# Seventh precomputed expert pair, and the choice transposes and gate exponentials moved into the tail of the precompute loop

A Trainium2 kernel in raw Bass, reviewed for correctness before it was run.

## The reference

~~~python
import math
import jax, jax.numpy as jnp
from jax import lax
import numpy as np
D_MODEL = 1024
BATCH = 1
SEQ = 1024
DEPTH = 1
CHUNK = 64
POOL_WIDTH = 512
POOL_WINDOWS = (2, 4, 8, 16)
POOL_GROUPS = len(POOL_WINDOWS)
POOL_GROUP_DIM = POOL_WIDTH // POOL_GROUPS
HEAD_DIM = 64
N_Q_HEADS = 8
N_KV_HEADS = 2
GQA_GROUP = N_Q_HEADS // N_KV_HEADS
WINDOW = 128
WINDOW_CHUNKS = WINDOW // CHUNK
ROPE_THETA = 500000.0
ROT_DIM = HEAD_DIM // 4
Q_WIDTH = N_Q_HEADS * HEAD_DIM
KV_WIDTH = N_KV_HEADS * HEAD_DIM
IN_WIDTH = POOL_WIDTH + Q_WIDTH + 2 * KV_WIDTH + 2 * D_MODEL
SPLITS = (POOL_WIDTH,
          POOL_WIDTH + Q_WIDTH,
          POOL_WIDTH + Q_WIDTH + KV_WIDTH,
          POOL_WIDTH + Q_WIDTH + 2 * KV_WIDTH,
          POOL_WIDTH + Q_WIDTH + 2 * KV_WIDTH + D_MODEL)
PEER_HEADS = 8
PEER_QDIM = 256
PEER_HALF = PEER_QDIM // 2
N_KEYS = 128
N_EXPERTS = N_KEYS * N_KEYS
PEER_TOPK = 16
PEER_BLOCK = 128
EPS = 1e-6
kernel_name = "chunk_causal_pool_swa_peer_hybrid"
def rms_norm(x, g):
    xf = x.astype(jnp.float32)
    r = lax.rsqrt(jnp.mean(xf * xf, axis=-1, keepdims=True) + EPS)
    return (xf * r * g.astype(jnp.float32)).astype(x.dtype)
def rope_tables(seq):
    pos = jnp.arange(seq, dtype=jnp.float32)
    inv = ROPE_THETA ** (-jnp.arange(0, ROT_DIM, 2, dtype=jnp.float32) / ROT_DIM)
    ang = pos[:, None] * inv[None, :]
    return jnp.cos(ang)[:, None, :], jnp.sin(ang)[:, None, :]
def apply_partial_rope(t, cos, sin):
    tf = t.astype(jnp.float32)
    half = ROT_DIM // 2
    r1, r2, rest = tf[..., :half], tf[..., half:ROT_DIM], tf[..., ROT_DIM:]
    out = jnp.concatenate([r1 * cos - r2 * sin, r2 * cos + r1 * sin, rest], axis=-1)
    return out.astype(t.dtype)
def pool_mixer(p, w_grp, scale):
    B, S, _ = p.shape
    pf = p.astype(jnp.float32)
    cs = jnp.concatenate([jnp.zeros((B, 1, POOL_WIDTH), jnp.float32),
                          jnp.cumsum(pf, axis=1)], axis=1)
    t = jnp.arange(S)
    outs = []
    for g, w in enumerate(POOL_WINDOWS):
        sl = slice(g * POOL_GROUP_DIM, (g + 1) * POOL_GROUP_DIM)
        c = cs[..., sl]
        lo = jnp.maximum(t + 1 - w, 0)
        cnt = (t + 1 - lo).astype(jnp.float32)[None, :, None]
        mean = (c[:, t + 1] - c[:, lo]) / cnt
        pooled = (mean - pf[..., sl]).astype(p.dtype)
        outs.append(jnp.einsum('bsc,cd->bsd', pooled, w_grp[g]))
    return jnp.concatenate(outs, axis=-1) * scale
def window_attention(q, k, v, sinks):
    B, S = q.shape[:2]
    n_c = S // CHUNK
    qc = q.reshape(B, n_c, CHUNK, N_KV_HEADS, GQA_GROUP, HEAD_DIM)
    kc = k.reshape(B, n_c, CHUNK, N_KV_HEADS, HEAD_DIM)
    vc = v.reshape(B, n_c, CHUNK, N_KV_HEADS, HEAD_DIM)
    pad = ((0, 0), (1, 0), (0, 0), (0, 0), (0, 0))
    kb = jnp.concatenate([jnp.pad(kc[:, :-1], pad), kc], axis=2)
    vb = jnp.concatenate([jnp.pad(vc[:, :-1], pad), vc], axis=2)
    scores = jnp.einsum('bcqhgd,bckhd->bchgqk', qc, kb).astype(jnp.float32)
    scores = scores * (1.0 / math.sqrt(HEAD_DIM))
    key_slot = jnp.arange(WINDOW_CHUNKS * CHUNK)
    valid = (key_slot[None, :] >= CHUNK) | (jnp.arange(n_c)[:, None] > 0)
    scores = jnp.where(valid[None, :, None, None, None, :], scores, -1e30)
    sink = sinks.astype(jnp.float32).reshape(N_KV_HEADS, GQA_GROUP)
    sink = jnp.broadcast_to(sink[None, None, :, :, None, None], scores.shape[:-1] + (1,))
    probs = jax.nn.softmax(jnp.concatenate([scores, sink], axis=-1), axis=-1)[..., :-1]
    out = jnp.einsum('bchgqk,bckhd->bcqhgd', probs.astype(v.dtype), vb)
    return out.reshape(B, S, Q_WIDTH)
def peer_layer(h, w_q, keys_1, keys_2, expert_down, expert_up):
    B, S, D = h.shape
    T = B * S
    ht = h.reshape(T, D)
    q = (ht @ w_q).reshape(T, PEER_HEADS, PEER_QDIM)
    s1 = jnp.einsum('thd,kd->thk', q[..., :PEER_HALF], keys_1).astype(jnp.float32)
    s2 = jnp.einsum('thd,kd->thk', q[..., PEER_HALF:], keys_2).astype(jnp.float32)
    v1, i1 = lax.top_k(s1, PEER_TOPK)
    v2, i2 = lax.top_k(s2, PEER_TOPK)
    cand = (v1[..., :, None] + v2[..., None, :]).reshape(T, PEER_HEADS, PEER_TOPK * PEER_TOPK)
    vals, ci = lax.top_k(cand, PEER_TOPK)
    e_idx = (jnp.take_along_axis(i1, ci // PEER_TOPK, axis=-1) * N_KEYS
             + jnp.take_along_axis(i2, ci % PEER_TOPK, axis=-1))
    gates = jax.nn.softmax(vals, axis=-1)
    n_blk = T // PEER_BLOCK
    def block(args):
        hb, eb, gb = args
        u = jnp.take(expert_down, eb, axis=0)
        act = jax.nn.gelu(jnp.einsum('td,thkd->thk', hb, u).astype(jnp.float32))
        wv = (gb * act).astype(expert_up.dtype)
        vv = jnp.take(expert_up, eb, axis=0)
        return jnp.einsum('thk,thkd->td', wv, vv)
    y = lax.map(block, (ht.reshape(n_blk, PEER_BLOCK, D),
                        e_idx.reshape(n_blk, PEER_BLOCK, PEER_HEADS, PEER_TOPK),
                        gates.reshape(n_blk, PEER_BLOCK, PEER_HEADS, PEER_TOPK)))
    return y.reshape(B, S, D).astype(h.dtype)
def setup_inputs(seed: int = 0) -> dict:
    key = jax.random.key(seed)
    ks = jax.random.split(key, 17)
    f32 = jnp.float32
    n = lambda k, shape: jax.random.normal(k, shape, f32)
    return {
        "x": n(ks[0], (BATCH, SEQ, D_MODEL)),
        "g_mix": 1.0 + 0.02 * n(ks[1], (DEPTH, D_MODEL)),
        "w_in": n(ks[2], (DEPTH, D_MODEL, IN_WIDTH)) * D_MODEL ** -0.5,
        "w_pool_grp": n(ks[3], (DEPTH, POOL_GROUPS, POOL_GROUP_DIM, POOL_GROUP_DIM)) * POOL_GROUP_DIM ** -0.5,
        "pool_scale": 1.0 + 0.02 * n(ks[4], (DEPTH, POOL_WIDTH)),
        "attn_sinks": 0.5 * n(ks[5], (DEPTH, N_Q_HEADS)),
        "w_branch_pool": n(ks[6], (DEPTH, POOL_WIDTH, D_MODEL)) * POOL_WIDTH ** -0.5,
        "w_branch_attn": n(ks[7], (DEPTH, Q_WIDTH, D_MODEL)) * Q_WIDTH ** -0.5,
        "w_out": n(ks[8], (DEPTH, D_MODEL, D_MODEL)) * D_MODEL ** -0.5,
        "g_ffn": 1.0 + 0.02 * n(ks[9], (DEPTH, D_MODEL)),
        "w_peer_q": n(ks[10], (DEPTH, D_MODEL, PEER_HEADS * PEER_QDIM)) * D_MODEL ** -0.5,
        "peer_keys_1": n(ks[11], (DEPTH, N_KEYS, PEER_HALF)) * PEER_HALF ** -0.5,
        "peer_keys_2": n(ks[12], (DEPTH, N_KEYS, PEER_HALF)) * PEER_HALF ** -0.5,
        "expert_down": n(ks[13], (DEPTH, N_EXPERTS, D_MODEL)) * D_MODEL ** -0.5,
        "expert_up": n(ks[14], (DEPTH, N_EXPERTS, D_MODEL)) * PEER_HEADS ** -0.5,
        "g_final": 1.0 + 0.02 * n(ks[15], (D_MODEL,)),
    }
def reference(x, g_mix, w_in, w_pool_grp, pool_scale, attn_sinks, w_branch_pool,
              w_branch_attn, w_out, g_ffn, w_peer_q, peer_keys_1, peer_keys_2,
              expert_down, expert_up, g_final):
    B, S, _ = x.shape
    cos, sin = rope_tables(S)
    for l in range(DEPTH):
        h = rms_norm(x, g_mix[l])
        z = h @ w_in[l]
        p, q, k, v, gate_pool, gate_attn = jnp.split(z, SPLITS, axis=-1)
        q = apply_partial_rope(q.reshape(B, S, N_Q_HEADS, HEAD_DIM), cos, sin)
        k = apply_partial_rope(k.reshape(B, S, N_KV_HEADS, HEAD_DIM), cos, sin)
        v = v.reshape(B, S, N_KV_HEADS, HEAD_DIM)
        y_pool = pool_mixer(p, w_pool_grp[l], pool_scale[l]) @ w_branch_pool[l]
        y_attn = window_attention(q, k, v, attn_sinks[l]) @ w_branch_attn[l]
        merged = jax.nn.sigmoid(gate_pool) * y_pool + jax.nn.sigmoid(gate_attn) * y_attn
        x = x + merged @ w_out[l]
        x = x + peer_layer(rms_norm(x, g_ffn[l]), w_peer_q[l], peer_keys_1[l],
                           peer_keys_2[l], expert_down[l], expert_up[l])
    return rms_norm(x, g_final)
_drawn_inputs = setup_inputs
def setup_inputs(seed=0):
    import zlib
    import numpy as np
    out = dict(_drawn_inputs(seed))
    spreads = {}
    factors = {'g_mix': 2.83, 'pool_scale': 9.47, 'attn_sinks': 64.0, 'g_final': 23.536, 'g_ffn': 22.391}
    for name, (base, spread) in spreads.items():
        noise = np.random.default_rng([zlib.crc32(name.encode()), seed]).standard_normal(out[name].shape)
        drawn = base * np.exp(spread * noise) if base else spread * noise
        out[name] = __import__('jax').numpy.asarray(drawn.astype(out[name].dtype))
    for name, factor in factors.items():
        out[name] = (out[name] * factor).astype(out[name].dtype)
    return out
~~~

## The kernel before

This version passed the check below.

Parts that the change does not touch are left out, as marked.

~~~python
from contextlib import ExitStack
import concourse.bass as bass
from concourse import mybir
import numpy as np
P = 128
D = 1024
KD = D // P
T = 1024
TG = 512
NG = T // TG
TT = TG // P
NBLK = T // P
POOL_W = 512
NPOOL = 4
PAD = 16
NH = 8
HD = 64
CH = 64
WK = CH + P
PH = 8
NK = 128
NPAIR = NK // 2
TOPK = 16
NSEL = PH * TOPK
EPS = 1e-6
DB = 3
ND = NBLK - DB
DT = ND * P
LEAD = (TT - DB) * P
DENSE = [*range(TT, NBLK), *range(DB, TT)]
SPLIT = ((0, 2), (2, ND))
HALF_ROW = TOPK // 2
NCAND = TOPK + (HALF_ROW - 1) * HALF_ROW + HALF_ROW
NEG_BIG = -3.4028234e38
NBANK = 8
RING = 3
F32 = mybir.dt.float32
F32R = mybir.dt.float32r
U32 = mybir.dt.uint32
I32 = mybir.dt.int32
ALU = mybir.AluOpType
ACT = mybir.ActivationFunctionType
AX = mybir.AxisListType
TILES = ([("p", j) for j in range(NPOOL)] + [("k",), ("v",)] + [("q", j) for j in range(4)]
         + [("gp", 0), ("ga", 0), ("gp", 1), ("ga", 1), ("b", 0), ("b", 1)]
         + [(n, m) for m in range(2, KD) for n in ("gp", "ga", "b")]
         + [("out", k) for k in range(KD)] + [("pq", n) for n in range(2 * PH)])
NTILE = len(TILES)
TILE = {tile: i for i, tile in enumerate(TILES)}
C_IDENT = 0
C_PERM = C_IDENT + P
C_IOTA = C_PERM + P
NCONST = C_IOTA + P
NMASK = P + 4 * WK
V_GMIX, V_GFFN, V_PSCALE = 0, KD, 2 * KD
V_SINK = V_PSCALE + NPOOL
NVEC = V_SINK + NH
R_COS, R_SIN, R_CNT = 0, TG, 2 * TG
NROPE = R_CNT + NPOOL * PAD
PRE = list(range(4, NPAIR, 10))
NPRE = 2 * len(PRE)
LAST = NG * NTILE + NPRE
EARLY = [("gp", 0), ("ga", 0), ("gp", 1), ("ga", 1)]
EARLY_BEHIND = {0: EARLY[2], 2: EARLY[3]}
LATE = {0: 4, 2: 5, 4: 6, 6: 7}
FIRST_LATE = min(LATE.values())
LOOKUPS = {1: (4, 0), 2: (4, 1), 3: (5, 0), 4: (5, 1), 5: (6, 0), 6: (6, 1), 7: (7, 0)}
def mixer_jobs():
    jobs = [("xT", k) for k in range(KD)]
    jobs += [("p", j) for j in range(NPOOL)] + [("k",), ("v",), ("rot", 0)]
    for j in range(4):
        jobs += [("q", j)]
        if j == 0:
            jobs += [("vT",)]
        if j:
            jobs += [("rot", j)]
    jobs += [("rot", 4), EARLY[0]]
    jobs += [("sc", t, i) for t in range(2) for i in range(4)] + [EARLY[1]]
    for t in range(TT):
        jobs += [("pT", t, i) for i in range(4)] + [("grp", t), ("pv", t)]
        if t + 2 < TT:
            jobs += [("sc", t + 2, i) for i in range(4)]
        if t in EARLY_BEHIND:
            jobs += [EARLY_BEHIND[t]]
    for m in range(KD):
        jobs += [j for j in (("gp", m), ("ga", m)) if j not in EARLY] + [("bp", m), ("ba", m)]
    jobs += [("xo", t, n) for t in range(TT) for n in range(2)]
    jobs += [("xT2", k) for k in range(KD)]
    jobs += [("pq", 0)]
    for n in range(2 * PH):
        if n + 1 < 2 * PH:
            jobs += [("pq", n + 1)]
        jobs += [("ss", n)]
    return {job: n for n, job in enumerate(jobs)}
JOBS = mixer_jobs()
NORMS = [(g, n) for g in range(NG) for n in range(2)]
ROOTS = {norm: ((0,), (1,), (2,), (3,)) for norm in NORMS}
ROOTS[0, 0] = ((0, 1), (2, 3))
ROOTS[1, 0] = ((0, 1, 2, 3),)
SCALES = {norm: ("dve", "dve", "act", "both") for norm in NORMS}
SCALES[0, 0] = ("dve", "pool", "act", "dve")
SCALES[1, 0] = ("act", "act", "act", "act")
def roots_until(g, n, t):
    before = sum(len(ROOTS[norm]) for norm in NORMS[:NORMS.index((g, n))])
    return before + [t in of for of in ROOTS[g, n]].index(True) + 1
def scales_until(engine, g, n, t):
    of = [who for norm in NORMS[:NORMS.index((g, n))] for who in SCALES[norm]] + list(SCALES[g, n][:t + 1])
    return sum(who == engine or who == "both" and engine != "pool" for who in of)
SPLIT_OUT = KD - RING
NJ = len(JOBS)
NJ += -NJ % NBANK
def mixer(nc, io, scr):
    with ExitStack() as ctx:
        room = (nc.sbuf_base + 31) // 32 * 32
        taken = [0]
        def place(name, shape, dt=F32, at=None):
            size = 4
            for n in shape[1:]:
                size *= n
            if at is None:
                at = taken[0]
                taken[0] += (size + 31) // 32 * 32
            return nc.alloc_sbuf_tensor_at(f"m_{name}", shape, dt, offset=room + at)
        def here():
            return taken[0]
        def sem(name):
            return ctx.enter_context(nc.semaphore(name))
        banks = [ctx.enter_context(nc.psum_tensor(f"bank{i}", [P, 512], F32)) for i in range(NBANK)]
# ... lines 129 to 133 left out
        const = place("const", [P, NCONST])
        sel_all = place("sel", [P, 2, ND, NSEL])
        gate_all = place("gate", [P, ND, NSEL])
        at_cols = here()
        end_choice = room + here()
        sel, gate = sel_all[:, :, 0:TT], gate_all[:, 0:TT]
        vecs = place("vecs", [P, NVEC])
        keys = place("keys", [P, 2, NK])
# ... lines 142 to 168 left out
        carry = place("carry", [P, NPOOL, PAD])
        cols = place("cols", [P, 3, DT], F32, at_cols)
        pre = place("pre", [P, 2, DT], F32, at_q)
        kT = place("kT", [P, CH + TG])
        v = place("v", [P, 1 + TT, P])
# ... lines 174 to 321 left out
        def _(sp):
# ... lines 323 to 340 left out
            for g in range(NG):
                for i in range(NTILE):
# ... lines 343 to 352 left out
                    if i == TILE["pq", 6] and g + 1 == NG:
                        sp.wait_ge(h32_out, 16)
                        sp.wait_ge(x2_out, 16 * NBLK)
                        for t in range(TT):
                            wait_scaled(sp, g, 1, t)
                        sp.dma_start(x[:, 0], scr["h2T"]).then_inc(lead_in, 16)
                        sp.wait_ge(choice_out, 64)
                        sp.dma_start(sel_all[:, 0, TT], scr["sel1"][DB]).then_inc(lead_in, 16)
                        sp.dma_start(sel_all[:, 1, TT], scr["sel2"][DB]).then_inc(lead_in, 16)
                        sp.dma_start(gate_all[:, TT], scr["gate"][DB]).then_inc(lead_in, 16)
                    if i == TILE["pq", 4] and g + 1 < NG:
                        sp.wait_ge(x2_out, 16 * (g + 1) * TT)
# ... lines 365 to 372 left out
            for i in range(NPRE):
                if NG * NTILE + RING + i < LAST:
                    load_tile(NG * NTILE + RING + i)
                sp.wait_ge(pre_kept, i + 1)
                sp.dma_start(scr["pre"][i], pre[:, i % 2]).then_inc(pre_out[i % 2], 16)
            sp.wait_ge(x2_out, 16 * NBLK)
            sp.wait_ge(h2_out, 16 * DB)
            sp.wait_ge(choice_out, 64)
            sp.wait_ge(lead_in, 64)
            for i in range(2):
                sp.wait_ge(pre_out[i], 8 * NPRE)
        @block.tensor
        def _(pe):
            pe.sem_inc(job_full, NJ)
            pe.wait_ge(consts_in, 16 * 2)
            for g in range(NG):
# ... lines 389 to 422 left out
                def turn_normed(name, n):
                    for t, ks in [(t, ks) for ks in (range(KD - 2), range(KD - 2, KD)) for t in range(TT - 1)] + [(TT - 1, range(KD))]:
                        wait_scaled(pe, g, n, t)
                        for k in ks:
                            out = begin(name, k) if t == 0 else bank(name, k)
                            ins = nc.tensor.transpose(out[:, t * P:(t + 1) * P], scaled_place(g, n, t)[:, k * P:(k + 1) * P], ident)
                            if t == TT - 1:
                                ins.then_inc(job_full, 1)
# ... lines 431 to 436 left out
                def partner(i):
                    out = begin("rot", i)
                    pe.wait_ge(raw_ready, g * 5 + i + 1)
                    nc.tensor.matmul(out[:], const[:, C_PERM:C_PERM + P], zr[:, i % 2],
                                     start=True, stop=True).then_inc(job_full, 1)
                partner(0)
# ... lines 443 to 450 left out
                def scores(t):
# ... lines 452 to 459 left out
                    for i in range(4):
                        out = begin("sc", t, i)
                        nc.tensor.matmul(out[:, 0:2 * WK], mask[:, 0:P], unseen, start=True, stop=False)
                        for e in range(2):
                            hd = 2 * i + e
                            kv = slice(hd // 4 * HD, (hd // 4 + 1) * HD)
                            ins = nc.tensor.matmul(out[:, e * WK:(e + 1) * WK], q4[kv, hd % 4, t * P:(t + 1) * P],
                                                   kT[kv, t * P:t * P + WK], start=False, stop=e == 1)
                        ins.then_inc(job_full, 1)
# ... lines 469 to 472 left out
                for t in range(TT):
# ... lines 474 to 479 left out
                    if g == 0 and t == 0:
                        pe.wait_ge(late_in, 16 * 3)
                    nc.tensor.matmul(out[:], wgrp[:, t], pooled[:, t], start=True, stop=True).then_inc(job_full, 1)
                    out = begin("pv", t)
                    pe.wait_ge(prT_ready, g * 4 * TT + 4 * t + 4)
                    if t == 0:
                        pe.wait_ge(v_ready, g + 1)
                    for kv in range(2):
                        for e in range(2):
                            ins = nc.tensor.matmul(out[kv * HD:(kv + 1) * HD], v[:, t + e, kv * HD:(kv + 1) * HD],
                                                   prT[:, 8 * kv + 4 * e:8 * kv + 4 * e + 4].rearrange("p j c -> p (j c)"),
                                                   start=e == 0, stop=e == 1)
# ... lines 492 to 510 left out
                    w_hi, w_lo = (w[:, (g * NTILE + TILE["out", k]) % RING] for w in (whi, wlo))
                    return term(out[:], mhi(k)[:, ts], mlo[:, k, ts], w_hi[:, ds], w_lo[:, ds], k == 0, k == KD - 1)
                for k in range(SPLIT_OUT):
                    weights("out", k)
                    pe.wait_ge(m_low, g * KD + k + 1)
                    for t in range(TT):
                        for n in range(2):
                            ins = out_term(k, t, n)
                    ins.then_inc(out_used, 1)
                pe.wait_ge(m_low, g * KD + KD)
                for of, ks in (((0, 1), range(SPLIT_OUT, KD - 1)), ((0, 1), (KD - 1,)), ((2,), range(SPLIT_OUT, KD))):
                    weights("out", ks[-1])
                    for t in of:
                        for n in range(2):
                            for k in ks:
                                ins = out_term(k, t, n)
                            if k == KD - 1:
                                ins.then_inc(job_full, 1)
                for k in range(SPLIT_OUT, KD):
                    for n in range(2):
                        ins = out_term(k, TT - 1, n)
                        if k == KD - 1:
                            ins.then_inc(job_full, 1)
                    if k < KD - 1:
                        ins.then_inc(out_used, 1)
                turn_normed("xT2", 1)
                def against_keys(n):
                    out = begin("ss", n)
                    pe.wait_ge(qd_ready, g * 2 * PH + n + 1)
                    for t in range(TT):
                        ins = nc.tensor.matmul(out[:, t * P:(t + 1) * P], qd[:, n % 4, t * P:(t + 1) * P],
                                               keys[:, n % 2], start=True, stop=True)
                    ins.then_inc(job_full, 1)
                project(("pq", 0), ("pq", 0), half=1)
                for n in range(2 * PH):
                    if n + 1 < 2 * PH:
                        project(("pq", n + 1), ("pq", n + 1))
                    against_keys(n)
                pe.wait_ge(ss_ready, g * 2 * PH + 2 * PH)
                pe.wait_ge(qd_ready, g * 2 * PH + 2 * PH)
                if NJ > len(JOBS):
                    pe.sem_inc(job_full, NJ - len(JOBS))
            pe.wait_ge(lead_low, 1)
            for i in range(NPRE):
                n = NG * NTILE + i
                pe.wait_ge(w_low, n + 1)
                if i >= NBANK // 2:
                    pe.wait_ge(pre_kept, i - NBANK // 2 + 1)
                for half, (a, b) in enumerate(SPLIT):
                    out = banks[2 * i % NBANK + half][:, 0:(b - a) * P].rearrange("p (t c) -> p t c", c=P)
                    for k in range(KD):
                        at = slice(k * P, (k + 1) * P)
                        ins = term(out, whi[:, n % RING, at], wlo[:, n % RING, at], hT[:, k, a:b], hlo[:, a:b, at],
                                   k == 0, k == KD - 1)
                ins.then_inc(pre_done, 1)
            pe.wait_ge(lead_in, 64)
            pe.wait_ge(pre_kept, NPRE)
            pe.wait_ge(chosen, NG * PH - 1)
            pe.wait_ge(last_chosen, 1)
            for n in range(3 * ND):
                if n == ND:
                    pe.wait_ge(topk_done, NG)
                if n == 2 * ND:
                    pe.wait_ge(last_chosen, 2)
                src = (sel_all[:, 0], gate_all[:], sel_all[:, 1])[n // ND][:, n % ND]
                ins = nc.tensor.transpose(banks[n // 4][:, n % 4 * P:(n % 4 + 1) * P], src, ident)
                if n % 4 == 3 or n + 1 == 3 * ND:
                    ins.then_inc(sel_turned, 1)
        @block.scalar
        def _(act):
            made = [0]
            def tile_high(to):
                while made[0] < min(to, LAST):
                    n = made[0]
                    act.wait_ge(tile_in[n % RING], 16 * (n // RING + 1))
                    if n >= RING:
                        wait_used(act, n - RING)
                    nc.scalar.activation(whi[:, n % RING], raw[:, n % RING], ACT.Copy).then_inc(w_high, 1)
                    made[0] += 1
            def squares(t, to):
                return nc.scalar.activation(to, x[:, t], ACT.Square, accum_out=ssq[:, t:t + 1])
            def root(g, n, of):
                act.wait_ge(var_ready, roots_until(g, n, of[0]))
                at = slice(of[0], of[-1] + 1)
                nc.scalar.activation(std[:, at], var[:, at], ACT.Sqrt).then_inc(std_ready, 1)
            def scaled(g, n, t):
                act.wait_ge(rinv_ready, roots_until(g, n, t))
                ds = part_scaled("act", g, n, t)
                nc.scalar.activation(scaled_place(g, n, t)[:, ds], x[:, t, ds], ACT.Copy,
                                     scale=rinv[:, t:t + 1]).then_inc(h_by["act"], 1)
            def sqrt_soon(of):
                nc.scalar.activation(small[:, 20:21], of, ACT.Sqrt, scale=0.0)
            def turned(g, n, ks=range(KD)):
                for k in ks:
                    job = ("xT2" if n else "xT", k)
                    wait_job(act, g, *job)
                    gain = vecs[:, (V_GFFN if n else V_GMIX) + k:(V_GFFN if n else V_GMIX) + k + 1]
                    nc.scalar.activation(hT[:, k, 0:TT], by_tile(bank(*job)[:]), ACT.Copy, scale=gain).then_inc(hT_ready, 1)
                    if n and g == 0:
                        nc.scalar.activation(h32[:, k], bank(*job)[:, TG - LEAD:], ACT.Copy, scale=gain).then_inc(h32_ready, 1)
            def keep_raw(g, i, *job):
                wait_job(act, g, *job)
                if i >= 2:
                    act.wait_ge(roped, g * 5 + i - 1)
                nc.scalar.activation(zr[:, i % 2], bank(*job)[:], ACT.Copy).then_inc(raw_ready, 1)
            def gates_exp(g):
                act.wait_ge(garg_ready, g + 1)
                nc.scalar.activation(gate[:], gate[:], ACT.Exp).then_inc(gexp_ready, 1)
            act.wait_ge(x_in[0], 16)
            sqrt_soon(x[:, 0, 0:1])
# ... lines 621 to 631 left out
            act.wait_ge(mask_in, 16)
            nc.scalar.activation(mask[:], mask_in_f32[:], ACT.Copy).then_inc(mask_ready, 1)
            act.wait_ge(zeroed, 1)
            for g in range(NG):
# ... lines 636 to 638 left out
                for j in range(NPOOL):
                    wait_job(act, g, "p", j)
                    if g and j == 0:
                        act.wait_ge(carried, 3 * g)
                    nc.scalar.activation(pT[:, j, PAD:], bank("p", j)[:], ACT.Copy).then_inc(p_ready, 1)
                    after("p", j)
                keep_raw(g, 0, "k")
                after("k")
                wait_job(act, g, "v")
                nc.scalar.activation(q4[:, 3], bank("v")[:], ACT.Copy).then_inc(vT_kept, 1)
                after("v")
                for j in range(4):
                    keep_raw(g, 1 + j, "q", j)
                    after("q", j)
                    if j == 0:
                        wait_job(act, g, "vT")
                        nc.scalar.activation(v[:, 1:1 + TT].rearrange("p t c -> p (t c)"), bank("vT")[:],
                                             ACT.Copy).then_inc(v_ready, 1)
                def expon(t):
                    act.wait_ge(m_ready, g * TT + t + 1)
# ... lines 659 to 670 left out
                def keep_early(t):
                    wait_job(act, g, *EARLY[t])
                    nc.scalar.activation(sg[:, t // 2, t % 2], bank(*EARLY[t])[:], ACT.Copy).then_inc(early_kept, 1)
                    after(*EARLY[t])
                keep_early(0)
# ... lines 676 to 678 left out
                for t in range(TT):
                    wait_job(act, g, "grp", t)
                    nc.scalar.activation(ypT[:, t], bank("grp", t)[:], ACT.Copy,
                                         scale=vecs[:, V_PSCALE + t:V_PSCALE + t + 1]).then_inc(yp_ready, 1)
                    wait_job(act, g, "pv", t)
                    nc.scalar.activation(yaT[:, :, t * P:(t + 1) * P],
                                         bank("pv", t)[:].rearrange("p (j c) -> p j c", j=4), ACT.Copy).then_inc(yaT_ready, 1)
                    if t + 2 < TT:
                        expon(t + 2)
                    if t in EARLY_BEHIND:
                        keep_early(EARLY.index(EARLY_BEHIND[t]))
                def merge_high(m):
                    act.wait_ge(merged, g * KD + m + 1)
                    if m == KD // 2:
                        act.wait_ge(pooled_ready, (g + 1) * NPOOL)
                        if g + 1 < NG:
                            act.wait_ge(carried, 3 * g + 3)
                    nc.scalar.activation(mhi(m), sg[:, m % 2, 0], ACT.Copy).then_inc(m_high, 1)
                for m in range(KD):
                    for i, n in enumerate(("gp", "ga")):
# ... lines 699 to 711 left out
                for k in range(SPLIT_OUT):
                    after("out", k)
                    if g and k == 3:
                        gates_exp(g - 1)
                sqrt_soon(vecs[:, 0:1])
                for t in range(TT):
                    act.wait_ge(x2_ready, g * 2 * TT + 2 * t + 2)
                    squares(t, h[:, t]).then_inc(ssq_ready, 1)
                    root(g, 1, (t,))
                    if t == 2:
                        after("out", SPLIT_OUT)
                        scaled(g, 1, 2)
                scaled(g, 1, 3)
                turned(g, 1, range(KD // 2))
                after("out", SPLIT_OUT + 1)
                turned(g, 1, range(KD // 2, KD))
                after("out", KD - 1)
                def keep_q(n):
                    wait_job(act, g, "pq", n)
                    if n >= 4:
                        wait_job(act, g, "ss", n - 4)
                    nc.scalar.activation(qd[:, n % 4], bank("pq", n)[:], ACT.Copy).then_inc(qd_ready, 1)
                    after("pq", n)
                more = g + 1 < NG
                keep_q(0)
                for n in range(2 * PH):
                    if n + 1 < 2 * PH:
                        keep_q(n + 1)
                    wait_job(act, g, "ss", n)
                    if n == 0:
                        act.wait_ge(m_low, g * KD + KD)
                    nc.scalar.activation(s12[n // 4][:, n // 2 % 2, n % 2].rearrange("p t c -> p (t c)"), bank("ss", n)[:],
                                         ACT.Copy).then_inc(ss_ready, 1)
                    if more and n == 7:
                        for t in range(TT):
                            act.wait_ge(x_in[t], 16 * (g + 2))
                            ins = squares(t, junk[t][:])
                        ins.then_inc(ssq_ready, 1)
                    if more and n == 9:
                        root(g + 1, 0, range(TT))
                    if more and n >= 12:
                        for t in {12: (0, 1), 13: (2, 3)}.get(n, ()):
                            scaled(g + 1, 0, t)
                    if not more and n == 7:
                        act.wait_ge(lead_in, 64)
                        nc.scalar.activation(hT[:, :, TT], x[:, 0].rearrange("p (k n) -> p k n", k=KD),
                                             ACT.Copy).then_inc(lead_high, 1)
                if more:
                    turned(g + 1, 0)
            for i in range(NPRE):
                act.wait_ge(pre_done, i + 1)
                if i >= 2:
                    act.wait_ge(pre_out[i % 2], 16 * (i // 2))
                for half, (a, b) in enumerate(SPLIT):
                    ins = nc.scalar.activation(pre[:, i % 2, a * P:b * P], banks[2 * i % NBANK + half][:, 0:(b - a) * P], ACT.Copy)
                ins.then_inc(pre_kept, 1)
                tile_high(NG * NTILE + i + RING + 1)
            gates_exp(NG - 1)
            flat = cols[:].rearrange("p i n -> p (i n)")
            for n in range(0, 3 * DT, 512):
                act.wait_ge(sel_turned, n // 512 + 1)
                size = min(512, 3 * DT - n)
                nc.scalar.activation(flat[:, n:n + size], banks[n // 512][:, 0:size], ACT.Copy).then_inc(sel_kept, 1)
        @block.gpsimd
        def _(pool):
            own, made = [0], [0]
            def link(ins):
                own[0] += 1
                ins.then_inc(pool_own, 1)
                pool.wait_ge(pool_own, own[0])
            def tile_low(to):
                while made[0] < min(to, LAST):
                    n = made[0]
                    pool.wait_ge(w_high, n + 1)
                    nc.gpsimd.tensor_tensor(wlo[:, n % RING], raw[:, n % RING], whi[:, n % RING].bitcast(F32),
                                            ALU.subtract).then_inc(w_low, 1)
                    made[0] += 1
            def pool_mean(g, j):
                pool.wait_ge(p_ready, g * NPOOL + j + 1)
                src, lo = pT[:, j], 0
                for i in range(j + 1):
                    lo += 1 << i
                    dst = sums[:, i % 2]
                    link(nc.gpsimd.tensor_tensor(dst[:, lo:], src[:, lo:], src[:, lo - (1 << i):PAD + TG - (1 << i)], ALU.add))
                    src = dst
                head = src[:, PAD:2 * PAD]
                link(nc.gpsimd.tensor_tensor(head, head, rope[:, R_CNT + j * PAD:R_CNT + (j + 1) * PAD], ALU.mult))
                link(nc.gpsimd.tensor_scalar(src[:, PAD:], src[:, PAD:], 1.0 / (2 << j), None, ALU.mult))
                nc.gpsimd.tensor_tensor(pooled[:, j], src[:, PAD:], pT[:, j, PAD:], ALU.subtract).then_inc(pooled_ready, 1)
                pool.wait_ge(pooled_ready, g * NPOOL + j + 1)
            def choose(g, hd, i, between=None):
                cols = slice(hd * TOPK, (hd + 1) * TOPK)
                of = hits if g + 1 == NG or hd < FIRST_LATE else hits_late
                if (g, hd) == (NG - 1, PH - 1):
                    return
                pool.wait_ge(hit_ready, g * 2 * PH + 2 * hd + i + 1)
                hit = of[i][:].rearrange("p (t k) j -> p t k j", t=TT)
                link(nc.gpsimd.tensor_tensor(hit, hit, itopf[:, i].unsqueeze(2)
                                             .to_broadcast([P, TT, TOPK, TOPK]), ALU.mult))
                if between is not None:
                    tile_low(between)
                for n in (8, 4, 2, 1):
                    dst = hit[:, :, :, 0:n] if n > 1 else sel[:, i, :, cols].unsqueeze(3)
                    link(nc.gpsimd.tensor_tensor(dst, hit[:, :, :, 0:n], hit[:, :, :, n:2 * n], ALU.add))
                if i == 0:
                    return
                if g + 1 == NG:
                    pool.sem_inc(chosen, 1)
                    return
                scaled = of[0][:].rearrange("p n j -> p (n j)")[:, 0:TT * TOPK].rearrange("p (t k) -> p t k", t=TT)
                link(nc.gpsimd.tensor_scalar(scaled, sel[:, 0, :, cols], float(NK), None, ALU.mult))
                link(nc.gpsimd.tensor_tensor(scaled, scaled, sel[:, 1, :, cols], ALU.add))
                nc.gpsimd.tensor_copy(eidx[:, :, cols], scaled).then_inc(chosen, 1)
                pool.wait_ge(chosen, g * PH + hd + 1)
            def keep_choice(g):
                pool.wait_ge(topk_done, g + 1)
                of = slice(g * TT, (g + 1) * TT)
                for name, src in (("sel1", sel[:, 0]), ("sel2", sel[:, 1]), ("eidx", eidx[:]), ("gate", gate[:])):
                    if name != "eidx" or g + 1 < NG:
                        pool.dma_start(scr[name][of].rearrange("t p n -> p t n"), src).then_inc(choice_out, 16)
            nc.gpsimd.memset(pr[:, :, 0:CH], 0.0)
# ... lines 833 to 838 left out
            for g in range(NG):
# ... lines 840 to 888 left out
                else:
                    for hd in range(FIRST_LATE - 1):
                        choose(g, hd, 0)
                        tile_low(min(first + NTILE + RING, made[0] + 1))
                        choose(g, hd, 1)
                        tile_low(min(first + NTILE + RING, made[0] + 2))
                    tile_low(first + NTILE + RING)
                    choose(g, FIRST_LATE - 1, 0)
# ... lines 897 to 901 left out
        def _(dve):
# ... lines 903 to 955 left out
            def top_pairs(g, hd, values, places, to, low_parts=None):
# ... lines 957 to 975 left out
                if g * PH + hd:
                    dve.wait_ge(chosen, g * PH + hd)
                mark(nc.vector.tensor_copy(itopf[:], places[:]))
                row, low, is_last = cijf[:, 0], cijf[:, 1], spot[:, 1]
# ... lines 980 to 995 left out
            def last_choice(i):
                hit = hits[i][:].rearrange("p (t k) j -> p t k j", t=TT)
                dve.wait_ge(hit_ready, (NG * PH - 1) * 2 + i + 1)
                link(nc.vector.tensor_tensor(hit, hit, itopf[:, i].unsqueeze(2).to_broadcast([P, TT, TOPK, TOPK]), ALU.mult))
                nc.vector.tensor_reduce(sel[:, i, :, (PH - 1) * TOPK:], hit, AX.X, ALU.add).then_inc(last_chosen, 1)
            def gates_start():
                by_head = gate[:].rearrange("p t (h k) -> p t h k", h=PH)
# ... lines 1003 to 1005 left out
            def gates_end(g):
# ... lines 1007 to 1010 left out
                nc.vector.tensor_tensor(by_head, by_head, gsm[:].unsqueeze(3).to_broadcast([P, TT, PH, TOPK]),
                                        ALU.mult).then_inc(topk_done, 1)
                dve.wait_ge(topk_done, g + 1)
            for of in ROOTS[0, 0]:
                norm_start(0, 0, of)
# ... lines 1016 to 1161 left out
TC = 64
NTC = DT // TC
QUADS = TC // 4
SOON = 8
SPLIT_AHEAD = 16
def gate_table(nc, io, scr, kept, late):
    ROH = 4
    NQUAD = NTC * QUADS
    const, cols = kept["const"], kept["cols"]
    chunk_out, first_out = late["chunk_out"], late["first_out"]
    with ExitStack() as ctx:
        def sem(name):
            return ctx.enter_context(nc.semaphore(name))
# ... lines 1175 to 1177 left out
        banks = [ctx.enter_context(nc.psum_tensor(f"tbank{i}", [P, 512], F32)) for i in range(ROH)]
        iota = ctx.enter_context(nc.psum_tensor("tiota", [P, P], F32))[:]
# ... lines 1180 to 1205 left out
        def _(act):
            nc.scalar.activation(iota, const[:, C_IOTA:C_IOTA + P], ACT.Copy).then_inc(iota_ready, 1)
            for u in range(NQUAD):
                c, t = u // QUADS, u % QUADS * 4
                if t == 0 and c >= 2:
                    act.wait_ge(chunk_out[c % 2], 16 * (c // 2))
                if u + SPLIT_AHEAD == NQUAD:
                    act.wait_ge(late["tdown_in"][0], 16)
                    nc.scalar.activation(late["tdown_hi"][:, 0], late["tdown"][:, 0], ACT.Copy).then_inc(late["down_high"], 1)
                act.wait_ge(quad_done, u + 1)
                nc.scalar.activation(out[:, c % 2].rearrange("p q e t -> p t (q e)")[:, t:t + 4],
                                     banks[u % ROH][:].rearrange("p (t i) -> p t i", t=4), ACT.Copy).then_inc(quad_kept, 1)
        @block.vector
        def _(dve):
# ... lines 1220 to 1236 left out
RU = 8
VAR_BEHIND, ROOT_BEHIND, RINV_BEHIND, APPLY_BEHIND = 1, 3, 5, 7
LAST_ROOTS = ((0, 1, 2), (3, 4))
BY_POOL = 3
ROWS = [(kind, b, k) for b in range(DB) for kind in ("dot", "up")
        for k in range(NSEL)]
NROW = len(ROWS)
def row_at(kind, b, k):
    return ROWS.index((kind, b, k))
SHARE = [3 if p + 1 in PRE or p + 1 == NPAIR else 10 if p else 6 for p in range(NPAIR)]
# ... lines 1247 to 1252 left out
def places_of_experts(nc, io, scr, kept, ctx):
# ... lines 1254 to 1262 left out
    def sem(name):
        return ctx.enter_context(nc.semaphore(name))
# ... lines 1265 to 1305 left out
def experts(nc, io, scr, kept, late):
# ... lines 1307 to 1313 left out
    with ExitStack() as ctx:
        def sem(name):
            return ctx.enter_context(nc.semaphore(name))
        abank = ctx.enter_context(nc.psum_tensor("abank", [P, 2, 512], F32))
        ybank = [ctx.enter_context(nc.psum_tensor(f"ybank{i}", [P, 512], F32)) for i in range(4)]
        acc = ctx.enter_context(nc.psum_tensor("acc", [P, D], F32))
# ... lines 1320 to 1347 left out
        def _(sp):
# ... lines 1349 to 1353 left out
            def load_pre(p, q):
                read = PRE.index(p) and PRE[PRE.index(p) - 1]
                sp.wait_ge(gl_ready if read else w_low, halves(read, q))
                sp.dma_start(w[:, q], scr["pre"][2 * PRE.index(p) + q]).then_inc(pre_in[q], 16)
            def load_tup(p, q):
                sp.wait_ge(up_low, 2 * (p - 1) + q + 1)
# ... lines 1360 to 1504 left out
        def _(act):
            def down_high_of(p, q):
# ... lines 1507 to 1509 left out
                if p:
                    act.wait_ge(a_ready, halves(normal(p) - 1, q))
                nc.scalar.activation(tdown_hi[:, q], tdown[:, q], ACT.Copy).then_inc(down_high, 1)
            def up_high_of(p, q):
                act.wait_ge(tup_in[q], 16 * (p + 1))
                if p >= 2:
                    act.wait_ge(y_ready, 2 * ND * (p - 1))
                if p == 1:
                    act.wait_ge(chunk_out[1], 16 * (NTC // 2))
                nc.scalar.activation(tup_hi[p % 2][:, q], tup[:, q], ACT.Copy).then_inc(up_high, 1)
            def expert_gelu(p, q, half):
                cols = slice(SPLIT[half][0] * P, SPLIT[half][1] * P)
                src, dst = down_out(half), weight_place(p, q, half)
                if p in PRE:
                    if half == 0:
                        act.wait_ge(pre_in[q], 16 * (PRE.index(p) + 1))
                    act.wait_ge(w_low, halves(p, q, half) - 2)
                    src = w[:, q, cols]
# ... lines 1528 to 1530 left out
            def weights_high(p, q, half):
                cols = slice(SPLIT[half][0] * P, SPLIT[half][1] * P)
                act.wait_ge(w_ready, halves(p, q, half))
                if p >= 2:
                    act.wait_ge(y_ready, 2 * ND * (p - 1))
                nc.scalar.activation(w_hi[p % 2][:, q, cols], weight_place(p, q, half), ACT.Copy).then_inc(w_high, 1)
            def keep_h2(b):
                act.wait_ge(h2_in, 16 * (b + 1))
                if b:
                    act.wait_ge(acc_read, b)
                nc.scalar.activation(h2_row[:], h2[:], ACT.Copy).then_inc(h2_kept, 1)
            def root(c, at):
                act.wait_ge(var_ready, c + 1)
# ... lines 1544 to 1587 left out
            def squares(t):
                act.wait_ge(y_added, 2 * (ND * (NPAIR - 1) + t + 1))
                nc.scalar.activation(junk[t], y[:, t], ACT.Square, accum_out=stat[:, 0, t:t + 1]).then_inc(ssq_ready, 1)
            def scaled(t):
                act.wait_ge(rinv_ready, 1)
                nc.scalar.activation(y[:, t], y[:, t], ACT.Copy, scale=stat[:, 3, t:t + 1]).then_inc(y_scaled, 1)
            junk = [tdown[:, 0], tdown[:, 1], tup[:, 0], tup[:, 1], h2[:]]
            act.wait_ge(down_low, 2 * normal(NPAIR))
            act.wait_ge(up_low, 2 * NPAIR)
            act.wait_ge(h2_kept, DB)
            squares(0)
# ... lines 1599 to 1758 left out
def build(nc, io):
    scr = {n: nc.dram_tensor(f"all_{n}", shape, dt, kind="Internal").ap() for n, shape, dt in (
# ... lines 1761 to 1779 left out
def constants():
# ... lines 1781 to 1799 left out
    for base in (0, HD):
        table[0, base:base + rot] = np.tile(np.cos(ang).T, (2, 1))
        table[1, base:base + rot] = np.tile(np.sin(ang).T, (2, 1))
# ... lines 1803 to 1823 left out
def kernel(**inputs):
# ... lines 1825 to 1828 left out
    io = {n: nc.dram_tensor(f"in_{n}", a.shape, F32, kind="ExternalInput").ap() for n, a in arrays.items()}
    io["out"] = nc.dram_tensor("out", (NBLK, P, D), F32, kind="ExternalOutput").ap()
# ... lines 1831 to 1834 left out
~~~

## The change

The change precomputes seven expert pairs in the mixer instead of six, by stepping `PRE` by nine. To shorten the mixer's tail, the tensor engine turns the first-key selections between the two halves of the last precomputed tile. The scalar engine takes the gate exponentials and the first column copy inside the same loop. The turned choices go to the four PSUM banks that start at `CHOICE_BANK`, so that they stay clear of the banks of the last two tiles.

~~~diff
--- before.py
+++ after.py
@@ -56,11 +56,12 @@
 V_SINK = V_PSCALE + NPOOL
 NVEC = V_SINK + NH
 R_COS, R_SIN, R_CNT = 0, TG, 2 * TG
 NROPE = R_CNT + NPOOL * PAD
-PRE = list(range(4, NPAIR, 10))
+PRE = list(range(4, NPAIR, 9))
 NPRE = 2 * len(PRE)
 LAST = NG * NTILE + NPRE
+CHOICE_BANK = 2 * NPRE % 8
 EARLY = [("gp", 0), ("ga", 0), ("gp", 1), ("ga", 1)]
 EARLY_BEHIND = {0: EARLY[2], 2: EARLY[3]}
 LATE = {0: 4, 2: 5, 4: 6, 6: 7}
 FIRST_LATE = min(LATE.values())
@@ -549,34 +550,39 @@
                 pe.wait_ge(ss_ready, g * 2 * PH + 2 * PH)
                 pe.wait_ge(qd_ready, g * 2 * PH + 2 * PH)
                 if NJ > len(JOBS):
                     pe.sem_inc(job_full, NJ - len(JOBS))
+            def turn_choice(n):
+                src = (sel_all[:, 0], gate_all[:], sel_all[:, 1])[n // ND][:, n % ND]
+                ins = nc.tensor.transpose(banks[CHOICE_BANK + n // 4][:, n % 4 * P:(n % 4 + 1) * P], src, ident)
+                if n % 4 == 3 or n + 1 == 3 * ND:
+                    ins.then_inc(sel_turned, 1)
             pe.wait_ge(lead_low, 1)
             for i in range(NPRE):
                 n = NG * NTILE + i
                 pe.wait_ge(w_low, n + 1)
                 if i >= NBANK // 2:
                     pe.wait_ge(pre_kept, i - NBANK // 2 + 1)
                 for half, (a, b) in enumerate(SPLIT):
+                    if i + 1 == NPRE and half == 1:
+                        pe.wait_ge(lead_in, 64)
+                        pe.wait_ge(pre_kept, NPRE - 2)
+                        pe.wait_ge(chosen, NG * PH - 1)
+                        pe.wait_ge(last_chosen, 1)
+                        for n in range(ND):
+                            turn_choice(n)
                     out = banks[2 * i % NBANK + half][:, 0:(b - a) * P].rearrange("p (t c) -> p t c", c=P)
                     for k in range(KD):
                         at = slice(k * P, (k + 1) * P)
                         ins = term(out, whi[:, n % RING, at], wlo[:, n % RING, at], hT[:, k, a:b], hlo[:, a:b, at],
                                    k == 0, k == KD - 1)
                 ins.then_inc(pre_done, 1)
-            pe.wait_ge(lead_in, 64)
-            pe.wait_ge(pre_kept, NPRE)
-            pe.wait_ge(chosen, NG * PH - 1)
-            pe.wait_ge(last_chosen, 1)
-            for n in range(3 * ND):
-                if n == ND:
-                    pe.wait_ge(topk_done, NG)
-                if n == 2 * ND:
-                    pe.wait_ge(last_chosen, 2)
-                src = (sel_all[:, 0], gate_all[:], sel_all[:, 1])[n // ND][:, n % ND]
-                ins = nc.tensor.transpose(banks[n // 4][:, n % 4 * P:(n % 4 + 1) * P], src, ident)
-                if n % 4 == 3 or n + 1 == 3 * ND:
-                    ins.then_inc(sel_turned, 1)
+            pe.wait_ge(topk_done, NG)
+            for n in range(ND, 2 * ND):
+                turn_choice(n)
+            pe.wait_ge(last_chosen, 2)
+            for n in range(2 * ND, 3 * ND):
+                turn_choice(n)
         @block.scalar
         def _(act):
             made = [0]
             def tile_high(to):
@@ -757,22 +763,28 @@
                         nc.scalar.activation(hT[:, :, TT], x[:, 0].rearrange("p (k n) -> p k n", k=KD),
                                              ACT.Copy).then_inc(lead_high, 1)
                 if more:
                     turned(g + 1, 0)
+            flat = cols[:].rearrange("p i n -> p (i n)")
+            def keep_cols(c):
+                n = 512 * c
+                act.wait_ge(sel_turned, c + 1)
+                size = min(512, 3 * DT - n)
+                nc.scalar.activation(flat[:, n:n + size], banks[CHOICE_BANK + c][:, 0:size], ACT.Copy).then_inc(sel_kept, 1)
             for i in range(NPRE):
+                if i == NPRE - 2:
+                    gates_exp(NG - 1)
+                if i == NPRE - 1:
+                    keep_cols(0)
                 act.wait_ge(pre_done, i + 1)
                 if i >= 2:
                     act.wait_ge(pre_out[i % 2], 16 * (i // 2))
                 for half, (a, b) in enumerate(SPLIT):
                     ins = nc.scalar.activation(pre[:, i % 2, a * P:b * P], banks[2 * i % NBANK + half][:, 0:(b - a) * P], ACT.Copy)
                 ins.then_inc(pre_kept, 1)
                 tile_high(NG * NTILE + i + RING + 1)
-            gates_exp(NG - 1)
-            flat = cols[:].rearrange("p i n -> p (i n)")
-            for n in range(0, 3 * DT, 512):
-                act.wait_ge(sel_turned, n // 512 + 1)
-                size = min(512, 3 * DT - n)
-                nc.scalar.activation(flat[:, n:n + size], banks[n // 512][:, 0:size], ACT.Copy).then_inc(sel_kept, 1)
+            for c in range(1, (3 * DT + 511) // 512):
+                keep_cols(c)
         @block.gpsimd
         def _(pool):
             own, made = [0], [0]
             def link(ins):
~~~

## The check

The check is the build for the chip, then a run in the instruction-level simulator with its race detector on. The run must end, and the outputs must be finite and agree with the reference within bounds. The ways it can end:

A. it passes
B. a data race: two accesses to the same memory (SBUF, PSUM or DRAM) that nothing orders, a PSUM bank conflict among them
C. a semaphore race: a wait that different increments can meet, or an increment or clear that is not ordered with a wait and can change what the wait sees
D. deadlock or hang: instructions wait on each other for ever, whether the build finds the cycle, the simulator stops, or the run times out
E. NaN or inf turns up in an output or on the way
F. wrong values: finite, but they differ from the reference by more than the check allows
G. a read of memory that was never written or still holds another tile's data, or an access out of bounds
H. the build refuses the kernel: no space, an operand or instruction that the hardware rules do not allow, or a check of the builder such as low-precision accumulation
I. the chip stops the program with an error

## The review, before the run

**Numbers.** `PRE` is 4, 13, 22, 31, 40, 49, 58, so `NPRE` = 14. `NTILE` is 58, `NG * NTILE` is 116 and `LAST` is 130. `CHOICE_BANK` = 28 % 8 = 4.

**PSUM banks: safe.**
- Tile i uses banks `2 * i % NBANK` and the next one: i=10 has 4/5, i=11 has 6/7, i=12 has 0/1, i=13 has 2/3.
- The 15 transposes use banks 4 to 7. `pe.wait_ge(pre_kept, NPRE - 2)` waits for 12, so tiles 0 to 11 are copied out and all four banks are free.
- `keep_cols(0)` reads bank 4 after n=3. PE then writes banks 5, 3, 6 and 7, never 4 again.
- Half 0 of tile 13 has closed its accumulation before the transposes start.

**Counts: safe.**
- `sel_turned` rises at n = 3, 7, 11 and 14, four times. `keep_cols` waits for 1 to 4, with sizes 512, 512, 512 and 384.
- Each `pre_out` gets 7 × 16 = 112 = `8 * NPRE`.

**Deadlock: none found.**
- At i=12 ACT stops in `gates_exp` for `garg_ready`. At i=13 it stops for `sel_turned`.
- PE's wait for 12 in `pre_kept` is met before `gates_exp`.
- Pool's last `tile_low` needs `w_high` 130, which `tile_high` supplies after i=10.
- In the shown code, `chosen` and `last_chosen` do not depend on `pre_done` 14.

**SBUF: partly visible.** `cols` overlays `vecs`, `keys` and what follows. `keep_cols(0)` now writes its first 2048 bytes while PE may still read `whi`, `wlo`, `hT` and `hlo` for tile 13. `vecs` and `keys` take 1152 of those bytes and are finished with. The owner of the remaining 896 is in omitted lines, so a small race risk stays. `PRE` now also holds odd pairs, and the helpers `normal`, `halves` and `weight_place` are not shown.

**Least trusted place: the name `n` in the tensor engine's precompute loop.**
- The loop sets `n = NG * NTILE + i`, which picks the weight slot in `whi[:, n % RING, at]` and `wlo[:, n % RING, at]`.
- The inserted block runs `for n in range(ND): turn_choice(n)` in the same Python function. It rebinds `n` before the matmuls of half 1 are built.
- For i=13, `n` should be 129, slot 129 % 3 = 0. Half 0 uses slot 0.
- After the inner loop `n` is 4, so half 1 uses slot 4 % 3 = 1.
- Slot 1 holds tile 127 (i=11). Tile 130 would be the next to take it, but it does not exist because `LAST` is 130.
- The read is therefore of written, stable data. PE has waited for `w_low` 130, which covers tile 127's parts. Neither a race nor NaN follows; the product is finite and uses the wrong experts.

**Effect on the result.**
- `pre[:, 1, 256:640]` for tile 13 holds h against tile 127's experts. It goes to `scr["pre"][13]`, which `load_pre` loads for p=58, q=1.
- The affected tokens are dense indices 2 to 4, which `DENSE` maps to blocks 6, 7 and 3: 384 tokens.
- One of 128 expert rows is wrong. Each token makes 128 selections, so about one selection per affected token on average uses a wrong activation.
- `g_ffn` is scaled by 22.4, so scores spread widely and the softmax is peaked. Where the wrong expert is a head's leading one, about an eighth of the expert sum is wrong. That should strike some tens of tokens.
- `g_final` of about 23.5 makes those errors of order several units, far beyond fp32 or split-precision rounding.

The inner loop needs another variable name, or the slot must be computed before it.

Chances: A 3%, B 5%, C 1%, D 3%, E 1%, F 84%, G 1%, H 2%, I 0%.

Forecast: F.

## The result

The version gave wrong values.

~~~text
output 0 (1, 1024, 1024): relative error 3.952e-02 (under 2e-2 is asked for); farthest at (0, 807, 67): -28.87955093383789 for 43.53056716918945
~~~

## Why

**The fault.** The tensor engine's precompute loop names its weight tile once per trip, with `n = NG * NTILE + i`. It uses that name later in the same trip to choose the ring slot, in `whi[:, n % RING, at], wlo[:, n % RING, at]`. The change put these lines between the two uses, at the start of half 1 on the last trip:

`for n in range(ND):`
`    turn_choice(n)`

A Python `for` opens no scope of its own, so this loop rebinds the `n` of the enclosing function. The instructions are built after that with the new value.

**The arithmetic.**
- `NTILE` is 58, so `NG * NTILE` is 116. `PRE` has seven pairs and `NPRE` is 14.
- On the last trip, i = 13, `n` is 129 and its slot is 129 % 3 = 0. Half 0 is built with slot 0, which is right.
- `ND` is 5, so the inner loop leaves `n` at 4. Half 1 is built with slot 4 % 3 = 1.
- Slot 1 last received tile 127, from trip i = 11. The next tile for that slot would be 130, but `LAST` is 130, so no such tile is made.

Half 1 therefore multiplies the right `hT` and `hlo` by the weights of tile 127. Those weights are fully written: PE waits for `w_low` 130 at the start of the trip. No later tile overwrites them. So neither an unwritten read nor a race arises, and the product is finite.

**How it reaches the output.** The scalar engine copies half 1 into `pre[:, 1, 256:640]`. The sync engine stores the buffer as `scr["pre"][13]`, and `load_pre` reads that back as `2 * PRE.index(p) + q` for p = 58, q = 1. The columns belong to dense indices 2 to 4. `DENSE` is 4, 5, 6, 7, 3, so these are blocks 6, 7 and 3. The reported farthest element is at token 807, and 807 // 128 = 6, which is one of the three. Tokens of those blocks that chose an expert of that tile get the activation of another tile's product.

**The repair.** None is shown. The smallest one is to give the inner loop a name of its own, for example `for turn in range(ND): turn_choice(turn)`. `n` then stays 129 and half 1 reads slot 0. Computing the slot once per trip, before the halves, would do as well. Either removes the cause and not just the symptom. Not run.

**What has nothing to do with it.** `turn_choice` has `n` as its parameter, which is local to it. The later loops over `range(ND, 2 * ND)` and `range(2 * ND, 3 * ND)` come after the last use of the tile number. By the counts, `CHOICE_BANK` = 4, the wait for `NPRE - 2`, the moved `gates_exp` and `keep_cols` neither cause nor mask the fault.

**What is not settled.** The message gives one place and one norm, not a map of the wrong tokens. Blocks 3, 6 and 7 hold 384 of the 1024 tokens, so block 6 fits the explanation without proving it alone. The size 3.952e-02 has not been derived. The change also brings odd pairs into `PRE` (13, 31, 49) and a seventh pair. Whether every helper in the omitted lines handles these is unknown, and so is whether the version passes once the name is repaired.

## On a chip

Yes. The slot is fixed when the instructions are built, so the chip would run the same matmuls on tile 127's weights and give finite wrong values, with nothing in this fault to raise an error. This rests on the kernel's code; no chip run is shown.

## The review in hindsight

The review named both the cause and the letter. The deciding step was to follow `n` past the inserted block: "It rebinds `n` before the matmuls of half 1 are built." It then took the slot with real numbers, 4 % 3 = 1 in place of 129 % 3 = 0. It also asked what slot 1 held. Because `LAST` is 130 and PE had waited for `w_low` 130, the slot held old but complete data, which ruled out a race and NaN from that read and left wrong values.

It predicted that blocks 6, 7 and 3 would be hit, and the reported token 807 lies in block 6. The race risk it kept for the early write into `cols` did not show in this run.

It spoke of errors "of order several units". The one element reported, the farthest, is about 72 away from the reference; the typical error of an affected token is not shown, so the estimate is neither confirmed nor refuted. The forecast did not depend on that figure.

## What to carry to other kernels

When a block is moved into the middle of a loop body, list the names it assigns and compare them with the names the body still uses afterwards, loop variables included. In a kernel built by Python, a rebound index can silently pick another slot of a ring. If that slot holds complete, stable data, that read shows no race and no unwritten data, and of the run's checks it is the comparison with the reference that can show it. Give special care to code guarded to run on one trip, since all other trips can stay right, as they do here.
